# Moving the first two FFN pair sums of each group from the Vector engine to a new GpSimd stream

A Trainium2 kernel in raw Bass, reviewed for correctness before it was run.

## The reference

~~~python
import jax, jax.numpy as jnp
from jax import lax
import numpy as np
D_MODEL = 2048
BATCH = 1
SEQ = 256
DEPTH = 1
HEAD_DIM = 128
N_HEADS_DIL = 8
N_HEADS_FOX = 8
D_DIL = N_HEADS_DIL * HEAD_DIM
D_FOX = N_HEADS_FOX * HEAD_DIM
DIL_PATTERNS = ((128, 1), (512, 4), (2048, 16))
MAX_WINDOW = 2048
Q_BLOCK = 128
ROPE_THETA = 500000.0
ROPE_DIM = HEAD_DIM // 4
D_FF = 5632
NORM_EPS = 1e-6
IN_SPLITS = (D_DIL, D_DIL, D_DIL, D_FOX, D_FOX, D_FOX, N_HEADS_FOX, D_MODEL, D_MODEL)
IN_COLS = sum(IN_SPLITS)
kernel_name = "hybrid_dilated_fox_gated_macaron"
def rmsnorm(x, g):
    xf = x.astype(jnp.float32)
    y = xf * lax.rsqrt(jnp.mean(xf * xf, axis=-1, keepdims=True) + NORM_EPS)
    return (y * g.astype(jnp.float32)).astype(x.dtype)
def swiglu(x, w_gate, w_up, w_down):
    return (jax.nn.silu(x @ w_gate) * (x @ w_up)) @ w_down
def split_heads(t, n_heads):
    b, s, _ = t.shape
    return t.reshape(b, s, n_heads, HEAD_DIM).transpose(0, 2, 1, 3)
def merge_heads(t):
    b, h, s, d = t.shape
    return t.transpose(0, 2, 1, 3).reshape(b, s, h * d)
def partial_rope(t):
    s = t.shape[2]
    half = ROPE_DIM // 2
    pos = jnp.arange(s, dtype=jnp.float32)
    inv_freq = ROPE_THETA ** (-jnp.arange(0, ROPE_DIM, 2, dtype=jnp.float32) / ROPE_DIM)
    ang = pos[:, None] * inv_freq[None, :]
    cos, sin = jnp.cos(ang), jnp.sin(ang)
    rot = t[..., :ROPE_DIM].astype(jnp.float32)
    x1, x2 = rot[..., :half], rot[..., half:]
    rotated = jnp.concatenate([x1 * cos - x2 * sin, x2 * cos + x1 * sin], axis=-1)
    return jnp.concatenate([rotated.astype(t.dtype), t[..., ROPE_DIM:]], axis=-1)
def dilated_attention(q, k, v):
    b, h, s, dh = q.shape
    n_blocks = s // Q_BLOCK
    pad = ((0, 0), (0, 0), (MAX_WINDOW, 0), (0, 0))
    kp = jnp.pad(k, pad)
    vp = jnp.pad(v, pad)
    qb = q.reshape(b, h, n_blocks, Q_BLOCK, dh).transpose(2, 0, 1, 3, 4)
    def block(args):
        qblk, blk = args
        t0 = blk * Q_BLOCK
        nums, dens, maxs = [], [], []
        for w, d in DIL_PATTERNS:
            length = w + Q_BLOCK
            rows = length // d
            nq = Q_BLOCK // d
            start = t0 + MAX_WINDOW - w
            kr = lax.dynamic_slice_in_dim(kp, start, length, axis=2).reshape(b, h, rows, d, dh)
            vr = lax.dynamic_slice_in_dim(vp, start, length, axis=2).reshape(b, h, rows, d, dh)
            qr = qblk.reshape(b, h, nq, d, dh)
            sc = jnp.einsum('bhicd,bhrcd->bhcir', qr, kr, preferred_element_type=jnp.float32)
            r = jnp.arange(rows)
            ip = jnp.arange(nq)
            cc = jnp.arange(d)
            band = (r[None, :] >= ip[:, None]) & (r[None, :] <= ip[:, None] + w // d)
            valid = (t0 - w + r[None, :] * d + cc[:, None]) >= 0
            mask = band[None, :, :] & valid[:, None, :]
            sc = jnp.where(mask, sc, -jnp.inf)
            m = jnp.max(sc, axis=-1, keepdims=True)
            p = jnp.exp(sc - m)
            den = jnp.sum(p, axis=-1)
            num = jnp.einsum('bhcir,bhrcd->bhicd', p, vr.astype(jnp.float32))
            nums.append(num.reshape(b, h, Q_BLOCK, dh))
            dens.append(den.transpose(0, 1, 3, 2).reshape(b, h, Q_BLOCK))
            maxs.append(m[..., 0].transpose(0, 1, 3, 2).reshape(b, h, Q_BLOCK))
        num = jnp.stack(nums)
        den = jnp.stack(dens)
        mx = jnp.stack(maxs)
        wgt = jnp.exp(mx - jnp.max(mx, axis=0, keepdims=True))
        out = jnp.sum(num * wgt[..., None], axis=0) / jnp.sum(den * wgt, axis=0)[..., None]
        return out.astype(q.dtype)
    out = lax.map(block, (qb, jnp.arange(n_blocks)))
    return out.transpose(1, 2, 0, 3, 4).reshape(b, h, s, dh)
def forgetting_attention(q, k, v, log_f):
    b, h, s, dh = q.shape
    n_blocks = s // Q_BLOCK
    c = jnp.cumsum(log_f, axis=-1)
    qb = q.reshape(b, h, n_blocks, Q_BLOCK, dh).transpose(2, 0, 1, 3, 4)
    cb = c.reshape(b, h, n_blocks, Q_BLOCK).transpose(2, 0, 1, 3)
    kpos = jnp.arange(s)
    def block(args):
        qblk, cq, blk = args
        sc = jnp.einsum('bhqd,bhkd->bhqk', qblk, k, preferred_element_type=jnp.float32)
        sc = sc + cq[..., :, None] - c[:, :, None, :]
        qpos = blk * Q_BLOCK + jnp.arange(Q_BLOCK)
        sc = jnp.where(kpos[None, :] <= qpos[:, None], sc, -jnp.inf)
        p = jax.nn.softmax(sc, axis=-1)
        return jnp.einsum('bhqk,bhkd->bhqd', p.astype(v.dtype), v)
    out = lax.map(block, (qb, cb, jnp.arange(n_blocks)))
    return out.transpose(1, 2, 0, 3, 4).reshape(b, h, s, dh)
def setup_inputs(seed: int = 0) -> dict:
    key = jax.random.key(seed)
    ks = jax.random.split(key, 20)
    f32 = jnp.float32
    def w(k, shape, fan_in):
        return jax.random.normal(k, shape, f32) * fan_in ** -0.5
    def gain(k):
        return 1.0 + 0.02 * jax.random.normal(k, (DEPTH, D_MODEL), f32)
    return {
        "x": jax.random.normal(ks[0], (BATCH, SEQ, D_MODEL), f32),
        "ffn1_norm": gain(ks[1]),
        "ffn1_w_gate": w(ks[2], (DEPTH, D_MODEL, D_FF), D_MODEL),
        "ffn1_w_up": w(ks[3], (DEPTH, D_MODEL, D_FF), D_MODEL),
        "ffn1_w_down": w(ks[4], (DEPTH, D_FF, D_MODEL), D_FF),
        "mix_norm": gain(ks[5]),
        "w_in": w(ks[6], (DEPTH, D_MODEL, IN_COLS), D_MODEL),
        "b_forget": 4.0 + jax.random.normal(ks[7], (DEPTH, N_HEADS_FOX), f32),
        "b_gate_dil": 0.02 * jax.random.normal(ks[8], (DEPTH, D_MODEL), f32),
        "b_gate_fox": 0.02 * jax.random.normal(ks[9], (DEPTH, D_MODEL), f32),
        "w_proj_dil": w(ks[10], (DEPTH, D_DIL, D_MODEL), D_DIL),
        "w_proj_fox": w(ks[11], (DEPTH, D_FOX, D_MODEL), D_FOX),
        "w_out": w(ks[12], (DEPTH, D_MODEL, D_MODEL), D_MODEL),
        "ffn2_norm": gain(ks[13]),
        "ffn2_w_gate": w(ks[14], (DEPTH, D_MODEL, D_FF), D_MODEL),
        "ffn2_w_up": w(ks[15], (DEPTH, D_MODEL, D_FF), D_MODEL),
        "ffn2_w_down": w(ks[16], (DEPTH, D_FF, D_MODEL), D_FF),
        "final_norm": 1.0 + 0.02 * jax.random.normal(ks[17], (D_MODEL,), f32),
    }
def reference(x, ffn1_norm, ffn1_w_gate, ffn1_w_up, ffn1_w_down, mix_norm, w_in,
              b_forget, b_gate_dil, b_gate_fox, w_proj_dil, w_proj_fox, w_out,
              ffn2_norm, ffn2_w_gate, ffn2_w_up, ffn2_w_down, final_norm):
    split_points = list(np.cumsum(IN_SPLITS)[:-1])
    scale = HEAD_DIM ** -0.5
    for l in range(DEPTH):
        x = x + 0.5 * swiglu(rmsnorm(x, ffn1_norm[l]), ffn1_w_gate[l], ffn1_w_up[l], ffn1_w_down[l])
        h = rmsnorm(x, mix_norm[l])
        proj = h @ w_in[l]
        q_d, k_d, v_d, q_f, k_f, v_f, f_logit, g_d, g_f = jnp.split(proj, split_points, axis=-1)
        qa = partial_rope(split_heads(q_d, N_HEADS_DIL)) * scale
        ka = partial_rope(split_heads(k_d, N_HEADS_DIL))
        va = split_heads(v_d, N_HEADS_DIL)
        y_dil = merge_heads(dilated_attention(qa, ka, va))
        log_f = jax.nn.log_sigmoid((f_logit + b_forget[l]).astype(jnp.float32))
        log_f = log_f.transpose(0, 2, 1)
        qb_ = split_heads(q_f, N_HEADS_FOX) * scale
        kb_ = split_heads(k_f, N_HEADS_FOX)
        vb_ = split_heads(v_f, N_HEADS_FOX)
        y_fox = merge_heads(forgetting_attention(qb_, kb_, vb_, log_f))
        merged = (jax.nn.sigmoid(g_d + b_gate_dil[l]) * (y_dil @ w_proj_dil[l])
                  + jax.nn.sigmoid(g_f + b_gate_fox[l]) * (y_fox @ w_proj_fox[l]))
        x = x + merged @ w_out[l]
        x = x + 0.5 * swiglu(rmsnorm(x, ffn2_norm[l]), ffn2_w_gate[l], ffn2_w_up[l], ffn2_w_down[l])
    return rmsnorm(x, final_norm)
_drawn_inputs = setup_inputs
def setup_inputs(seed=0):
    import zlib
    import numpy as np
    out = dict(_drawn_inputs(seed))
    spreads = {}
    factors = {'ffn1_norm': 6.193,
     'mix_norm': 8.0,
     'b_gate_dil': 49.476,
     'b_gate_fox': 47.422,
     'ffn2_norm': 7.144,
     'final_norm': 7.996}
    for name, (base, spread) in spreads.items():
        noise = np.random.default_rng([zlib.crc32(name.encode()), seed]).standard_normal(out[name].shape)
        drawn = base * np.exp(spread * noise) if base else spread * noise
        out[name] = __import__('jax').numpy.asarray(drawn.astype(out[name].dtype))
    for name, factor in factors.items():
        out[name] = (out[name] * factor).astype(out[name].dtype)
    return out
~~~

## The kernel before

This version passed the check below.

Parts that the change does not touch are left out, as marked.

~~~python
import numpy as np
import concourse.bass as bass
from concourse import mybir
F32 = mybir.dt.float32
F32R = mybir.dt.float32r
BF16 = mybir.dt.bfloat16
ALU = mybir.AluOpType
ACT = mybir.ActivationFunctionType
AXIS_X = mybir.AxisListType.X
P = 128
SEQ = 256
TT = SEQ // P
D_MODEL = 2048
D_FF = 5632
HEADS = 8
D_MIX = HEADS * P
ROPE_DIM = P // 4
HALF = ROPE_DIM // 2
ROPE_THETA = 500000.0
PATTERNS = ((128, 1), (512, 4), (2048, 16))
EPS = 1e-6
SCALE = float(P) ** -0.5
MASKED = -1e30
CH = 512
KT = D_MODEL // P
CT = CH // P
NN = D_MODEL // CH
FF_CHUNKS = D_FF // CH
F_COL = 6 * D_MIX
G_COL = F_COL + HEADS
LOADS = 4
FFN_RING, MIX_RING = 6, 4
WIDE, HALF_W, DOWN = 8, 4, 8
FIRST, STEP = 2 * WIDE, 30
FIRST_LOADS, STEP_LOADS = FIRST // 2, 12
STEPS = FF_CHUNKS - 1
FFN_SLABS = FIRST + STEPS * STEP + DOWN
FFN_LOADS = FIRST_LOADS + STEPS * STEP_LOADS + DOWN // 2
MIX = FFN_SLABS
QKV_STEP = 3 * WIDE
FOX = MIX + 2 * QKV_STEP
MERGE = FOX + 2 * QKV_STEP
MERGE_FIRST = 2 * WIDE + 2 * HALF_W
MERGE_STEP = MERGE_FIRST + DOWN
MERGE_LAST = MERGE + MERGE_FIRST + (NN - 1) * MERGE_STEP
FFN2 = MERGE_LAST + DOWN
MIX_LOADS = (FFN2 - MIX) // 2
FFN_START = (0, FFN2)
FFN_LOAD = (0, FFN_LOADS + MIX_LOADS)
LAST = FIRST + STEPS * STEP
PAIRED = {0: 0, 11: 1}
DIRECT = {7: 0, 18: 2}
T3, T1, T2, T4 = 0, 1, 2, 3
S1, S2, S3, S4 = 0, 1, 2, 3
PAIR_SLABS = 7
PRODUCTS = (("sum", T3), ("sum", T1), ("gate", 1), ("sum", T4), ("gate", 0), ("sum", T2), ("up", 1))
SUMS = 8 * STEPS
FREE = (-6, -4, -2, 0, 5, 7, 9, 11, 16, 18, 20, 22)
GROUP_ORDER = (1, 0, 3, 2)
# ... lines 60 to 67 left out
C_ID, C_CUM, C_DIL, C_COS, C_SIN, C_TRI, C_END = 0, 128, 384, 640, 704, 768, 896
def constants():
# ... lines 70 to 78 left out
    for t in range(TT):
        ang = (t * P + p).astype(np.float32)[:, None] * inv_freq[None, :].astype(np.float32)
        at = t * ROPE_DIM
        c[:, C_COS + at:C_COS + at + ROPE_DIM] = np.tile(np.cos(ang), 2)
# ... lines 83 to 85 left out
class Place:
    def __init__(self, start, load, per=0, loads=0, i=None):
# ... lines 88 to 95 left out
        assert per % self.ring == 0
    def slab(self, offset):
        n = self.start + offset
        return n if self.i is None else self.i * self.per + n
    def slot(self, offset):
        return (self.start + offset - self.origin) % self.ring
    def landed(self, l):
        n = ((self.load + l) // LOADS + 1) * 16
        return n if self.i is None else self.i * (self.loads // LOADS * 16) + n
def mix_place(start, per=0, i=None):
    return Place(start, FFN_LOADS + (start - MIX) // 2, per, per // 2, i)
def first_place(f):
    return Place(FFN_START[f], FFN_LOAD[f])
def step_place(f, i=None):
    return Place(FFN_START[f] + FIRST, FFN_LOAD[f] + FIRST_LOADS, STEP, STEP_LOADS, i)
def final_step_place(f):
# ... lines 112 to 114 left out
def build(nc, x, ffn1_norm, ffn1_w_gate, ffn1_w_up, ffn1_w_down, mix_norm, w_in, b_forget,
# ... lines 116 to 127 left out
    def sb(name, shape, dt=F32):
        return nc.alloc_sbuf_tensor(name, shape, dt)
# ... lines 130 to 201 left out
    ps = nc.alloc_psum_tensor("ps", [P, 8, CH], F32)
    A, B, C, T = 0, 2, 4, 6
    SCORES, PROBS_T, QK_T, HEAD_OUT = 4, 5, 6, 7
    M1, M6, M7, M5, GATE, UP1, UP0 = 0, 1, 2, 3, 4, 6, 7
    DOWN_BANKS = (0, 2, 6, 4)
    FIRST_UP = 4
    PART_M1, PART_U3, PART_U2 = 0, 1, 2
    def slot_hi(place, offset):
        s = place.slot(offset)
        return w_hi[:, s] if s < MIX_RING else more_hi[:, s - MIX_RING]
    def slot_lo(place, offset):
        s = place.slot(offset)
        return w_lo[:, s] if s < MIX_RING else more_lo[:, s - MIX_RING]
    def raw_half(place, offset):
        return raw[:, offset // 2 % LOADS, offset % 2 * 2:offset % 2 * 2 + 2, :]
    def step_source(r):
        kind, g, o = step_slab(r)
        if kind == "down":
            l = STEP_LOADS - NN + o // 2
            return raw[:, l % LOADS, o % 2 * 2:o % 2 * 2 + 2, :], l
        if kind == "direct":
            l = 2 * GROUP_ORDER.index(g) + o // 2
            return raw[:, l % LOADS, o % 2 * 2:o % 2 * 2 + 2, :], l
        what, which = PRODUCTS[o]
        if what == "sum":
            return sums[:, which], None
        l = 4 * g + (what == "up")
        return raw[:, l % LOADS, which::2, :], l
    ident = tab[:, C_ID:C_ID + P]
    cum = tab[:, C_CUM:C_CUM + 2 * P]
    dil_bias = tab[:, C_DIL:C_DIL + 2 * P]
    def sem(name):
        return nc.alloc_semaphore(name)
    raw_landed = [sem(f"raw_landed{n}") for n in range(LOADS)]
    x_landed = [sem(f"x_landed{n}") for n in range(NN)]
    ident_landed = sem("ident_landed")
# ... lines 238 to 242 left out
    stored = sem("stored")
    summed = sem("summed")
    s_ready = sem("s_ready")
    s_hi = sem("s_hi")
# ... lines 247 to 249 left out
    hi_ready = sem("hi_ready")
    lo_ready = sem("lo_ready")
    slab_done = sem("slab_done")
    gains_raw = sem("gains_raw")
# ... lines 254 to 272 left out
    turned = sem("turned")
    qk_raw = sem("qk_raw")
    qk_out = sem("qk_out")
    f_split = sem("f_split")
    f_split_lo = sem("f_split_lo")
    ft_done = sem("ft_done")
    ft_copied = sem("ft_copied")
    f_done = sem("f_done")
    f_z_ready = sem("f_z_ready")
    f_abs_ready = sem("f_abs_ready")
    f_exp = sem("f_exp")
    f_soft_ready = sem("f_soft_ready")
    f_ready = sem("f_ready")
    f_neg_round = sem("f_neg_round")
    f_neg_split = sem("f_neg_split")
    tables_round = sem("tables_round")
    tables_split = sem("tables_split")
    scores = sem("scores")
    rowmax = sem("rowmax")
    exped = sem("exped")
    normed = sem("normed")
    pt_raw = sem("pt_raw")
    pt_copied = sem("pt_copied")
    head_out = sem("head_out")
    y_hi = sem("y_hi")
    y_lo = sem("y_lo")
    gate_pre = sem("gate_pre")
    gate_done = sem("gate_done")
    gated = sem("gated")
    gained = sem("gained")
    out_ready = [sem(f"out_ready{n}") for n in range(NN)]
    ADDED = {0: 1, "mix": 1 + FF_CHUNKS * NN, 1: 1 + (FF_CHUNKS + NN) * NN}
    ADDED_ALL = ADDED[1] + FF_CHUNKS * NN
    AT_BOUNDARY = (0, ADDED["mix"], ADDED[1], ADDED_ALL)
    COMBINED = 5
    HID = {0: 0, "mix": FF_CHUNKS * TT, 1: (FF_CHUNKS + NN) * TT}
    QK_TILES = 2 * 2 * TT
    QKV_TILES = 3 * 2 * TT
    DIL_SLOTS = {4 + 4 * s: s for s in range(HEADS + 2)}
    FOX_SLOTS = {2 * s: s for s in range(HEADS + 2)}
    block = nc.Block()
    with block:
        @block.sync
        def _(sp):
            sp.dma_start(gain_rows[0:KT, :], ffn1_norm.rearrange("l (k p) -> (l k) p", p=P))\
              .then_inc(gains_landed, 16)
            def load_x(n):
                sp.dma_start(xres[:, :, n * CH:(n + 1) * CH],
                             x_rows[:, :, n * CH:(n + 1) * CH]).then_inc(x_landed[n], 16)
            def load(place, offset, src):
                l = offset // 2
                if place.load + l >= LOADS:
                    sp.wait_ge(lo_ready, place.slab(offset - 2 * LOADS + 2))
                sp.dma_start(raw[:, l % LOADS], src).then_inc(raw_landed[l % LOADS], 16)
            def load_wide(place, offset, w, cols, k_tiles=KT):
                for kk in range(k_tiles // CT):
                    load(place, offset + 2 * kk, w[:, CT * kk:CT * (kk + 1), cols])
            def load_down(place, offset, w, k_tile):
                for n in range(NN):
                    load(place, offset + 2 * n, w[:, k_tile, n * CH:(n + 1) * CH])
            def load_step(place, l, src):
                sp.wait_ge(lo_ready, place.slab(FREE[l]))
                sp.dma_start(raw[:, l % LOADS], src).then_inc(raw_landed[l % LOADS], 16)
            def ffn(f):
                first = first_place(f)
                if f == 0:
                    load_x(0)
                    load_x(1)
                    for kk in range(NN):
                        load(first, 2 * kk, gate_w[0][:, CT * kk:CT * (kk + 1), 0:CH])
                        if kk + 2 < NN:
                            load_x(kk + 2)
                else:
                    load_wide(first, 0, gate_w[f], slice(0, CH))
                load_wide(first, WIDE, up_w[f], slice(0, CH))
                with sp.Fori(0, STEPS) as i:
                    place = step_place(f, i)
                    cols = bass.ds(i * CH + CH, CH)
                    for l, g in enumerate(GROUP_ORDER):
                        load_step(place, 2 * l, gate_w[f][:, CT * g:CT * (g + 1), cols])
                        load_step(place, 2 * l + 1, up_w[f][:, CT * g:CT * (g + 1), cols])
                    for n in range(NN):
                        load_step(place, 2 * NN + n, down_w[f][:, bass.ds(i * CT, CT), n * CH:(n + 1) * CH])
                load_down(last_place(f), 0, down_w[f], slice((FF_CHUNKS - 1) * CT, FF_CHUNKS * CT))
            ffn(0)
            with sp.Fori(0, 2) as i:
                place = mix_place(MIX, QKV_STEP, i)
                for part in range(3):
                    load_wide(place, part * WIDE, in_w, bass.ds(i * CH + part * D_MIX, CH))
            with sp.Fori(0, 2) as i:
                place = mix_place(FOX, QKV_STEP, i)
                for part in range(3):
                    load_wide(place, part * WIDE, in_w, bass.ds(i * CH + (3 + part) * D_MIX, CH))
            def merge(place, n, cols, proj_cols, gd_cols, gf_cols):
                if n is not None:
                    sp.wait_ge(gate_pre, n * (2 * TT))
                for g, b in enumerate((b_gate_dil, b_gate_fox)):
# ... lines 370 to 375 left out
            merge(mix_place(MERGE), None, slice(0, CH), slice(0, CH), slice(G_COL, G_COL + CH),
                  slice(G_COL + D_MODEL, G_COL + D_MODEL + CH))
            with sp.Fori(0, NN - 1) as i:
                place = mix_place(MERGE + MERGE_FIRST, MERGE_STEP, i)
                cols = bass.ds(i * CH + CH, CH)
# ... lines 381 to 397 left out
        def down_banks(n):
            return A if n % 2 == 0 else C
        def tiles(ap):
            return ap.rearrange("p (k c) -> p k c", c=P)
        @block.tensor
        def _(pe):
            def pe_loop(n):
                return nc.Fori(0, n, engines=(mybir.EngineType.PE,), hint_back_edge=True)
            def slab(place, offset, banks, lhs, k0, first, last):
                hi_w, lo_w = slot_hi(place, offset), slot_lo(place, offset)
                pe.wait_ge(lo_ready, place.slab(offset + 1))
                for j in range(2):
                    for t in range(TT):
# ... lines 411 to 417 left out
            def product(place, offset, bank, lhs, first, last):
                hi_w, lo_w = slot_hi(place, offset), slot_lo(place, offset)
                pe.wait_ge(lo_ready, place.slab(offset + 1))
                acc = ps[:, bank, :]
                for j in range(2):
# ... lines 423 to 433 left out
            def wide(place, offset, banks, o):
                slab(place, offset + o, (banks, banks + 1), of_x, 2 * o, o == 0, o == WIDE - 1)
            def wide_all(place, offset, banks):
                for o in range(WIDE):
                    wide(place, offset, banks, o)
            def transpose_x(b, n):
                for t in range(TT):
                    if b == 0:
                        pe.wait_ge(x_landed[n], 16)
                    else:
                        pe.wait_ge(added, AT_BOUNDARY[b] - (NN - n) + 1)
                    if n > 0:
# ... lines 446 to 541 left out
            def direct_up(place, offset, k0, first, last):
                hi_w, lo_w = slot_hi(place, offset), slot_lo(place, offset)
                pe.wait_ge(lo_ready, place.slab(offset + 1))
                for j in range(2):
                    for t, bank in ((0, UP0), (1, UP1)):
# ... lines 547 to 712 left out
        def _(act):
# ... lines 714 to 717 left out
            def round_slab(place, offset):
                if offset % 2 == 0:
                    act.wait_ge(raw_landed[offset // 2 % LOADS], place.landed(offset // 2))
                n = place.start + offset
                if place.origin <= n < place.origin + MIX_RING and n >= MIX:
                    act.wait_ge(slab_done, n - (5 if place.origin == MIX else MIX_RING - 1))
                elif n >= place.origin + place.ring:
                    act.wait_ge(slab_done, place.slab(offset - place.ring + 1))
                nc.scalar.activation(slot_hi(place, offset), raw_half(place, offset),
                                     ACT.Copy).then_inc(hi_ready, 1)
            def round_step(place, offset, count):
# ... lines 729 to 731 left out
                if l is None:
                    act.wait_ge(summed, count + 8 * q + 4 * g + (T3, T1, T2, T4).index(PRODUCTS[o][1]) + 1)
                else:
                    act.wait_ge(raw_landed[l % LOADS], place.landed(STEP_LOADS * q + l))
                act.wait_ge(slab_done, place.slab(offset - FFN_RING + 1))
                nc.scalar.activation(slot_hi(place, offset), src, ACT.Copy).then_inc(hi_ready, 1)
            def round_pairs(f, g):
# ... lines 739 to 792 left out
            def ffn(f, b):
                first = first_place(f)
                count = f * SUMS
                for o in range(FIRST):
# ... lines 797 to 815 left out
                    if o == WIDE - 1:
                        act.wait_ge(slab_done, first.slab(WIDE))
                        silu(ps[:, A:A + TT], b)
                def step(place, i, last):
                    merged = (i + f * STEPS) * COMBINED
                    for o in range(STEP):
                        if not last or o + FFN_RING < STEP:
                            round_step(place, o + FFN_RING, i * 8 + count)
                        else:
                            round_slab(last_place(f), o + FFN_RING - STEP)
                        if o == 2:
                            round_tokens(i * TT + HID[f], 0, T)
                        if o == 5:
                            round_tokens(i * TT + HID[f], 1, T)
                        if o == 16:
                            act.wait_ge(slab_done, place.slab(16))
                            nc.scalar.activation(partial[:, PART_M1], ps[:, M1], ACT.Copy)\
                              .then_inc(m1_copied, 1)
                        if o == 21:
                            act.wait_ge(combined, merged + 4)
                            silu(chunk_buf, b)
                        if last and o == STEP - DOWN + 4:
                            round_hidden(i * TT + HID[f] + TT, last_hi, A)
                with act.Fori(0, STEPS - 1) as i:
                    step(step_place(f, i), i, False)
                step(final_step_place(f), STEPS - 1, True)
                last_down(last_place(f), mix_place(MIX) if f == 0 else None, b + 1)
            round_x(0, 0)
            round_x(0, 1)
# ... lines 845 to 851 left out
            def evacuate(place, offset, part, banks, v_cols):
                act.wait_ge(rstd_ready, 2)
                act.wait_ge(slab_done, place.slab(offset))
                for t in range(TT):
                    dst = chunk_buf[:, t] if part < 2 else v_sb[:, t, v_cols]
                    factor = (rstd_q if part == 0 else rstd)[:, t:t + 1]
                    nc.scalar.activation(dst, ps[:, banks + t], ACT.Copy, scale=factor)\
                      .then_inc(evac, 1)
            def copy_qk(part, heads, t, count):
                act.wait_ge(qk_raw, count + 1)
                nc.scalar.activation((qT, kT)[part][:, heads, tokens(t)], tiles(ps[:, QK_T]),
                                     ACT.Copy).then_inc(qk_out, 1)
            with act.Fori(0, 2) as i:
                place = mix_place(MIX, QKV_STEP, i)
                for part, banks in enumerate((A, B, C)):
# ... lines 867 to 891 left out
            for c in range(6):
                half, part = divmod(c, 3)
                for o in range(WIDE):
# ... lines 895 to 908 left out
                    if o == WIDE - 1:
                        evacuate(place, e + 1, part, A if c % 2 == 0 else B,
                                 slice(D_MIX + half * CH, D_MIX + (half + 1) * CH))
            def sigmoids(g, count):
                for t in range(TT):
                    act.wait_ge(gate_pre, count + t + 1)
                    nc.scalar.activation(gate_buf[:, g, t], gate_buf[:, g, t], ACT.Sigmoid)\
                      .then_inc(gate_done, 1)
            place = mix_place(MERGE)
            for e in range(MERGE_FIRST):
                if e in FOX_SLOTS:
                    attend(FOX_SLOTS[e], HEADS)
                round_slab(place, e + MIX_RING)
                if e in (WIDE - 1, 2 * WIDE - 1):
                    sigmoids(e // WIDE, e // WIDE * TT)
            def merge(place, i, last):
                for o in range(MERGE_STEP):
                    round_slab(place, o + MIX_RING)
                    if o == WIDE - 1:
                        round_hidden(i * TT + HID["mix"])
                    if o in (WIDE - 1, 2 * WIDE - 1):
                        sigmoids(o // WIDE, i * (2 * TT) + (2 + o // WIDE) * TT)
                    if last and o == MERGE_FIRST + 3:
                        round_hidden(i * TT + HID["mix"] + TT, last_hi)
            with act.Fori(0, NN - 2) as i:
                merge(mix_place(MERGE + MERGE_FIRST, MERGE_STEP, i), i, False)
            merge(mix_place(MERGE_LAST - MERGE_STEP), NN - 2, True)
            last_down(mix_place(MERGE_LAST), first_place(1), 2)
            ffn(1, 2)
            take_root(3)
            act.wait_ge(rstd_ready, 4)
            for n in range(NN):
                act.wait_ge(gained, (n + 1) * TT)
                nc.scalar.activation(y_gain[:, 1, chunk(n)], y_gain[:, 1, chunk(n)], ACT.Copy,
                                     scale=rstd[:, 1:2]).then_inc(out_ready[n], 1)
        @block.vector
        def _(dve):
            chain = [0]
            def link(done):
                chain[0] += 1
                done.then_inc(small, 1)
                dve.wait_ge(small, chain[0])
            def split_slab(place, offset):
                dve.wait_ge(hi_ready, place.slab(offset + 1))
                nc.vector.tensor_tensor(slot_lo(place, offset), raw_half(place, offset),
                                        slot_hi(place, offset).bitcast(F32), ALU.subtract).then_inc(lo_ready, 1)
            def early_sums(place, q, g):
                gate, up = 0, 1
                dve.wait_ge(raw_landed[up], place.landed(STEP_LOADS * q + 4 * g + up))
                nc.vector.tensor_tensor(sums[:, T3], raw[:, up, 1::2, :], raw[:, up, 0::2, :],
                                        ALU.subtract).then_inc(summed, 1)
                dve.wait_ge(raw_landed[gate], place.landed(STEP_LOADS * q + 4 * g + gate))
                nc.vector.tensor_tensor(sums[:, T1], raw[:, up, 0::2, :], raw[:, gate, 0::2, :],
                                        ALU.subtract).then_inc(summed, 1)
            def split_step(place, offset, count, final=False):
                q, r = divmod(offset, STEP)
                if r in (10, STEP - 1) and not (final and r == STEP - 1):
                    early_sums(place, *((q, 1) if r == 10 else (q + 1, 0)))
                kind, g, o = step_slab(r)
                dve.wait_ge(hi_ready, place.slab(offset + 1))
                nc.vector.tensor_tensor(slot_lo(place, offset), step_source(r)[0],
                                        slot_hi(place, offset).bitcast(F32), ALU.subtract).then_inc(lo_ready, 1)
                if kind == "paired" and o in (0, 1):
                    done, gate = count + 8 * q + 4 * g, 0
                    if o == 0:
                        dve.wait_ge(summed, done + 1)
                        nc.vector.tensor_tensor(sums[:, T2], sums[:, T3], raw[:, gate, 0::2, :],
                                                ALU.add).then_inc(summed, 1)
                    else:
                        dve.wait_ge(summed, done + 3)
                        nc.vector.tensor_tensor(sums[:, T4], raw[:, gate, 1::2, :], sums[:, T2],
                                                ALU.subtract).then_inc(summed, 1)
            def sum_pairs(f, g):
                x0, x1 = (tiles(hidden[:, t]) for t in range(TT))
                link(nc.vector.tensor_tensor(pair_sums[:, S1], x1[:, 0::2], x1[:, 1::2], ALU.add))
                nc.vector.tensor_tensor(pair_sums[:, S3], x0[:, 0::2], x1[:, 0::2], ALU.subtract)
                link(nc.vector.tensor_tensor(pair_sums[:, S2], pair_sums[:, S1], x0[:, 0::2], ALU.subtract))
                nc.vector.tensor_tensor(pair_sums[:, S4], x0[:, 1::2], pair_sums[:, S2],
                                        ALU.subtract).then_inc(s_ready, 1)
                dve.wait_ge(s_ready, 2 * f + g + 1)
            def split_pairs(f, g):
                dve.wait_ge(s_hi, 2 * f + g + 1)
                nc.vector.tensor_tensor(pair_lo[:, :, 2 * g:2 * g + 2], pair_sums[:, :, :, :],
                                        pair_hi[:, :, 2 * g:2 * g + 2].bitcast(F32), ALU.subtract)\
                  .then_inc(s_lo, 1)
            def scale_x(b, n):
                for t in range(TT):
                    dve.wait_ge(xt_raw, (b * NN + n) * TT + t + 1)
                    if n > 0:
                        dve.wait_ge(xt_lo, (b * NN + n - 1) * TT + t + 1)
                    gain = gains[:, b * KT + n * CT:b * KT + (n + 1) * CT]
                    nc.vector.tensor_tensor(tiles(hidden[:, t]), tiles(ps[:, T + t]),
                                            gain.unsqueeze(2).broadcast_to([P, CT, P]),
                                            ALU.mult).then_inc(xt_scaled, 1)
                for t in range(TT):
                    dve.wait_ge(xt_hi, (b * NN + n) * TT + t + 1)
                    at = xT_hi[:, n * CT:(n + 1) * CT, tokens(t)]
                    nc.vector.tensor_tensor(xT_lo[:, n * CT:(n + 1) * CT, tokens(t)], tiles(hidden[:, t]),
                                            at.bitcast(F32), ALU.subtract).then_inc(xt_lo, 1)
            def take_mean(b):
                dve.wait_ge(squared, (b + 1) * NN * TT)
# ... lines 1010 to 1021 left out
            def split_tokens(count, t, bank, lo=hT_lo, hi=hT_hi):
                dve.wait_ge(ht_hi, count + t + 1)
                nc.vector.tensor_tensor(lo[:, :, tokens(t)], tiles(ps[:, bank]),
                                        hi[:, :, tokens(t)].bitcast(F32), ALU.subtract)\
                  .then_inc(ht_lo, 1)
            def split_hidden(count, lo=hT_lo, hi=hT_hi, banks=T):
                dve.wait_ge(hidden_ready, count + TT)
                for t in range(TT):
                    split_tokens(count, t, banks + t, lo, hi)
            def multiply_up(up, silu_count):
                for t in range(TT):
                    dve.wait_ge(silu_done, silu_count + t + 1)
                    nc.vector.scalar_tensor_tensor(hidden[:, t], up[t], rstd[:, t:t + 1],
                                                   chunk_buf[:, t], ALU.mult, ALU.mult)\
                      .then_inc(hidden_ready, 1)
            def add_down(place, offset, n, banks, factor):
                dve.wait_ge(slab_done, place.slab(offset))
                nc.vector.scalar_tensor_tensor(xres[:, :, chunk(n)], ps[:, banks:banks + TT], factor,
                                               xres[:, :, chunk(n)], ALU.mult, ALU.add)\
                  .then_inc(added, 1)
            def last_down(place, following, b, factor):
                for o in range(DOWN):
                    if o + place.ring < DOWN:
                        split_slab(place, o + place.ring)
                    elif following is not None and o < DOWN - 2:
                        split_slab(following, o + place.ring - DOWN)
                    if o % 2 == 1:
                        n = o // 2
                        add_down(place, o + 1, n, down_banks(n), factor)
                        if b == 2 and n == NN - 1:
                            sum_pairs(1, 0)
                        if b < 3 and o > 1:
                            scale_x(b, n - 1)
                        if b == 2 and n == NN - 1:
                            split_pairs(1, 0)
                        if b == 3:
                            dve.wait_ge(final_gain_landed, 16)
                            dve.wait_ge(added, AT_BOUNDARY[b] - (NN - n) + 1)
                            for t in range(TT):
                                nc.vector.tensor_tensor(y_gain[:, t, chunk(n)], xres[:, t, chunk(n)],
                                                        final_gain[:, chunk(n)], ALU.mult)\
                                  .then_inc(gained, 1)
                if b == 1:
                    scale_x(1, NN - 1)
                if b == 2:
                    for m in range(2, FFN_RING):
                        split_slab(following, m)
            def ffn(f, b):
                first = first_place(f)
                silu, count = f * FF_CHUNKS * TT, f * SUMS
                for o in range(FIRST):
                    m = o + FFN_RING
                    if m < FIRST:
                        if m == FIRST - 1:
                            early_sums(step_place(f), 0, 0)
                        split_slab(first, m)
                    else:
                        split_step(step_place(f), m - FIRST, count)
                    if b == 0 and o == 0:
                        split_pairs(0, 0)
                    if b == 0 and o in (1, 3):
                        scale_x(0, (o + 3) // 2)
                    if b > 0 and o == 1:
                        scale_x(b, NN - 1)
                    if o == WIDE - 3:
                        sum_pairs(f, 1)
                    if o == WIDE - 2:
                        split_pairs(f, 1)
                    if b == 0 and o == FIRST - 1:
                        dve.wait_ge(f_split, 1)
                        nc.vector.tensor_tensor(f_lo[:, :, :], f_raw[:, :, :], f_hi[:, :, :].bitcast(F32),
                                                ALU.subtract).then_inc(f_split_lo, 1)
                        dve.wait_ge(table_landed, 16)
                        for dst, src in ((dil_hi, dil_bias), (ident_r, ident), (cum_r, cum),
                                         (ident_b, ident), (tri_b, tab[:, C_TRI:C_TRI + P])):
                            nc.vector.tensor_copy(dst[:, :], src).then_inc(tables_round, 1)
                        dve.wait_ge(tables_round, 5)
                        nc.vector.tensor_tensor(dil_lo[:, :], dil_bias, dil_hi[:, :].bitcast(F32),
                                                ALU.subtract).then_inc(tables_split, 1)
                    if o == NN:
                        take_mean(b)
                        take_rstd(b)
                    if o == FIRST - 1:
                        dve.wait_ge(slab_done, first.slab(FIRST))
                        multiply_up([ps[:, FIRST_UP + t] for t in range(TT)], silu)
                def step(place, i, last):
                    hid, merged = i * TT + HID[f], (i + f * STEPS) * COMBINED
                    u3, u2 = partial[:, PART_U3], partial[:, PART_U2]
                    for o in range(STEP):
                        if not last or o + FFN_RING < STEP:
                            split_step(place, o + FFN_RING, i * 8 + count, last)
                        else:
                            split_slab(last_place(f), o + FFN_RING - STEP)
                        if o == 2:
                            split_tokens(hid, 0, T)
                        if o == 5:
                            split_tokens(hid, 1, T)
                        if o == 17:
                            dve.wait_ge(slab_done, place.slab(17))
                            dve.wait_ge(m1_copied, i + (f * STEPS + 1))
                            nc.vector.tensor_tensor(u2, ps[:, M6], partial[:, PART_M1],
                                                    ALU.add).then_inc(combined, 1)
# ... lines 1124 to 1132 left out
                        if o == 20:
                            dve.wait_ge(slab_done, place.slab(20))
                            nc.vector.tensor_tensor(chunk_buf[:, :, :], ps[:, GATE:GATE + TT],
                                                    partial[:, PART_M1:PART_U3 + 1], ALU.add)\
                              .then_inc(combined, 1)
                        if o == 22:
                            dve.wait_ge(slab_done, place.slab(22))
                            dve.wait_ge(combined, merged + 3)
                            nc.vector.tensor_tensor(up_sums[:, :, :], ps[:, UP1:UP1 + TT],
                                                    up_sums[:, :, :], ALU.add).then_inc(combined, 1)
                            dve.wait_ge(combined, merged + 5)
                            multiply_up([up_sums[:, 1 - t] for t in range(TT)], i * TT + (silu + TT))
                        if o > STEP - DOWN and o % 2 == 1:
                            n = (o - (STEP - DOWN)) // 2
                            add_down(place, o + 1, n, DOWN_BANKS[n], 0.5)
                        if last and o == STEP - DOWN + 4:
                            split_hidden(hid + TT, last_lo, last_hi, A)
                with dve.Fori(0, STEPS - 1) as i:
                    step(step_place(f, i), i, False)
                step(final_step_place(f), STEPS - 1, True)
                last_down(last_place(f), mix_place(MIX) if f == 0 else None, b + 1, 0.5)
            nc.vector.memset(inv_denom[:, :], 0.0).then_inc(added, 1)
            dve.wait_ge(gains_raw, 1)
# ... lines 1156 to 1167 left out
            def rotate(count, turn):
# ... lines 1169 to 1179 left out
                nc.vector.tensor_tensor(heads[:, :, :, HALF:ROPE_DIM], rope_a[:, :, :, HALF:ROPE_DIM],
                                        rope_b[:, :, :, 0:HALF], ALU.add).then_inc(rotated, 1)
            with dve.Fori(0, 2) as i:
                place = mix_place(MIX, QKV_STEP, i)
                for o in range(QKV_STEP):
# ... lines 1185 to 1188 left out
            def attend(s, h0):
                if s >= 2:
                    h = h0 + s - 2
                    dve.wait_ge(y_hi, h + 1)
                    nc.vector.tensor_tensor(yT_lo[:, h], ps[:, HEAD_OUT, 0:SEQ], yT_hi[:, h].bitcast(F32),
                                            ALU.subtract).then_inc(y_lo, 1)
                if s < HEADS:
                    h = h0 + s
# ... lines 1197 to 1207 left out
            for e in range(2 * QKV_STEP):
# ... lines 1209 to 1217 left out
                if e == 2:
# ... lines 1219 to 1225 left out
                    nc.vector.tensor_tensor(f_neg_lo[:, :, :], f_neg[:, :, :], f_neg_hi[:, :, :].bitcast(F32),
                                            ALU.subtract).then_inc(f_neg_split, 1)
                if e in DIL_SLOTS:
                    attend(DIL_SLOTS[e], 0)
                if e - 1 in DIL_SLOTS and DIL_SLOTS[e - 1] < HEADS:
                    normalise(DIL_SLOTS[e - 1])
            def gate_logits(place, offset, g, banks, landed):
                dve.wait_ge(gate_bias_landed, landed)
                dve.wait_ge(slab_done, place.slab(offset))
                for t in range(TT):
                    nc.vector.scalar_tensor_tensor(gate_buf[:, g, t], ps[:, banks + t], rstd[:, t:t + 1],
                                                   gate_bias[:, g], ALU.mult, ALU.add).then_inc(gate_pre, 1)
            def gate_projection(place, offset, g, banks, count):
                dve.wait_ge(slab_done, place.slab(offset))
                dve.wait_ge(gate_done, count)
                for t in range(TT):
# ... lines 1242 to 1293 left out
_INS = ["x", "ffn1_norm", "ffn1_w_gate", "ffn1_w_up", "ffn1_w_down", "mix_norm", "w_in", "b_forget",
        "b_gate_dil", "b_gate_fox", "w_proj_dil", "w_proj_fox", "w_out", "ffn2_norm", "ffn2_w_gate",
        "ffn2_w_up", "ffn2_w_down", "final_norm"]
def kernel(**inputs):
# ... lines 1298 to 1301 left out
    for name in _INS:
        a = np.ascontiguousarray(inputs[name])
        arrays[f"in_{name}"] = a
        args.append(nc.dram_tensor(f"in_{name}", a.shape, mybir.dt.from_np(a.dtype),
                                   kind="ExternalInput").ap())
    args.append(nc.dram_tensor("out_y", (1, SEQ, D_MODEL), F32, kind="ExternalOutput").ap())
# ... lines 1308 to 1311 left out
~~~

## The change

Each paired FFN group needs four weight combinations (T3, T1, T2, T4) built from the raw gate and up slabs before ACT rounds them. The change takes the first two, which depend only on landed weights, off the busy Vector engine and gives them to the idle GpSimd engine. GpSimd runs one loop per FFN over all ten steps, waits on `lo_ready` until the old sums are free and on `raw_landed` for the new weights, then increments `summed` as before. The Vector engine keeps T2 and T4, and the `summed` numbering stays at four per group.

~~~diff
--- before.py
+++ after.py
@@ -311,8 +311,25 @@
     DIL_SLOTS = {4 + 4 * s: s for s in range(HEADS + 2)}
     FOX_SLOTS = {2 * s: s for s in range(HEADS + 2)}
     block = nc.Block()
     with block:
+        @block.gpsimd
+        def _(pool):
+            gate, up = 0, 1
+            for f in range(2):
+                with pool.Fori(0, STEPS) as i:
+                    place = step_place(f, i)
+                    for g in range(2):
+                        if g == 0:
+                            pool.wait_ge(lo_ready, place.slab(-6))
+                        else:
+                            pool.wait_ge(lo_ready, place.slab(6))
+                        pool.wait_ge(raw_landed[up], place.landed(4 * g + up))
+                        nc.gpsimd.tensor_tensor(sums[:, T3], raw[:, up, 1::2, :], raw[:, up, 0::2, :],
+                                                ALU.subtract).then_inc(summed, 1)
+                        pool.wait_ge(raw_landed[gate], place.landed(4 * g + gate))
+                        nc.gpsimd.tensor_tensor(sums[:, T1], raw[:, up, 0::2, :], raw[:, gate, 0::2, :],
+                                                ALU.subtract).then_inc(summed, 1)
         @block.sync
         def _(sp):
             sp.dma_start(gain_rows[0:KT, :], ffn1_norm.rearrange("l (k p) -> (l k) p", p=P))\
               .then_inc(gains_landed, 16)
@@ -951,20 +968,10 @@
             def split_slab(place, offset):
                 dve.wait_ge(hi_ready, place.slab(offset + 1))
                 nc.vector.tensor_tensor(slot_lo(place, offset), raw_half(place, offset),
                                         slot_hi(place, offset).bitcast(F32), ALU.subtract).then_inc(lo_ready, 1)
-            def early_sums(place, q, g):
-                gate, up = 0, 1
-                dve.wait_ge(raw_landed[up], place.landed(STEP_LOADS * q + 4 * g + up))
-                nc.vector.tensor_tensor(sums[:, T3], raw[:, up, 1::2, :], raw[:, up, 0::2, :],
-                                        ALU.subtract).then_inc(summed, 1)
-                dve.wait_ge(raw_landed[gate], place.landed(STEP_LOADS * q + 4 * g + gate))
-                nc.vector.tensor_tensor(sums[:, T1], raw[:, up, 0::2, :], raw[:, gate, 0::2, :],
-                                        ALU.subtract).then_inc(summed, 1)
             def split_step(place, offset, count, final=False):
                 q, r = divmod(offset, STEP)
-                if r in (10, STEP - 1) and not (final and r == STEP - 1):
-                    early_sums(place, *((q, 1) if r == 10 else (q + 1, 0)))
                 kind, g, o = step_slab(r)
                 dve.wait_ge(hi_ready, place.slab(offset + 1))
                 nc.vector.tensor_tensor(slot_lo(place, offset), step_source(r)[0],
                                         slot_hi(place, offset).bitcast(F32), ALU.subtract).then_inc(lo_ready, 1)
@@ -1071,10 +1078,8 @@
                 silu, count = f * FF_CHUNKS * TT, f * SUMS
                 for o in range(FIRST):
                     m = o + FFN_RING
                     if m < FIRST:
-                        if m == FIRST - 1:
-                            early_sums(step_place(f), 0, 0)
                         split_slab(first, m)
                     else:
                         split_step(step_place(f), m - FIRST, count)
                     if b == 0 and o == 0:
~~~

## The check

The check is the build for the chip, then a run in the instruction-level simulator with its race detector on. The run must end, and the outputs must be finite and agree with the reference within bounds. The ways it can end:

A. it passes
B. a data race: two accesses to the same memory (SBUF, PSUM or DRAM) that nothing orders, a PSUM bank conflict among them
C. a semaphore race: a wait that different increments can meet, or an increment or clear that is not ordered with a wait and can change what the wait sees
D. deadlock or hang: instructions wait on each other for ever, whether the build finds the cycle, the simulator stops, or the run times out
E. NaN or inf turns up in an output or on the way
F. wrong values: finite, but they differ from the reference by more than the check allows
G. a read of memory that was never written or still holds another tile's data, or an access out of bounds
H. the build refuses the kernel: no space, an operand or instruction that the hardware rules do not allow, or a check of the builder such as low-precision accumulation
I. the chip stops the program with an error

## The review, before the run

**`summed` (least trust).** DVE used to make all four increments in program order: T3, T1, T2, T4. Now GpSimd makes T3 and T1 and DVE makes T2 and T4, on the same semaphore, and ACT still decodes a position from the count: `count + 8 * q + 4 * g + (T3, T1, T2, T4).index(...) + 1`.

Take f=0, i=0, g=0, with the count starting at 0.
- ACT needs `summed >= 1` for product 0 (T3). Only T3 can supply that.
- ACT needs `summed >= 2` for product 1 (T1).
- DVE splits product 0 after `hi_ready`, then runs `dve.wait_ge(summed, done + 1)` and issues T2, which increments `summed`.

T2's chain is T3, ACT round of product 0, DVE split of product 0, T2. T1 is nowhere in it. The `hi_ready` wait that would imply T1 belongs to the split of product 1, which comes after T2 in DVE's stream. T1 and T2 are therefore concurrent. The count 2 can be T3+T1 or T3+T2, and in the second case ACT reads `sums[:, T1]` while GpSimd is still writing it. The same holds for all 40 groups (2 FFNs, 10 steps, 2 groups).

Likely timing hides it. Each operand is 1024 fp32 elements per partition. By the Trainium skill's GPSIMD Engine Reference, a two-input GpSimd op takes about 2.6 cycles per element, so T1 ends roughly 2.2 µs after T3. The ACT copy takes about 1.0 µs, and the split and T2 about 1.2 µs each, so T2 lands near 3.5 µs. Values would probably be right, but timing is not an order, and the race detector is on. Waiting for `done + 2` before T2, or a separate semaphore for GpSimd, would close it.

**Other `summed` waits.** T4's `done + 3` needs T3, T1 and T2 together, so it is unambiguous. ACT's `done + 4` and `done + 3` are too. Totals match: 4 per group, 8 per step, 80 per FFN, equal to `SUMS`.

**Carry-over between groups.** For g=1 GpSimd waits `place.slab(6)`, meaning splits 0..5 are done. That includes product 3 (T4, rounded after `done + 4`) and product 5 (T2). All four earlier increments and every read of the old sums are then behind it. For g=0, `slab(-6)` means splits through offset 23 of the previous step are done, past paired products 11..17. Safe.

**`raw` reuse.** Load 4 overwrites the gate slot after `FREE[4] = 5`, and load 5 the up slot after `FREE[5] = 7`. Both follow split 3, which needs T4, whose `done + 3` wait needs T1. GpSimd's reads of both slots are finished by then. Safe.

**`raw_landed`.** `place.landed(4 * g + up)` gives loads 1 and 5, and the gate gives loads 0 and 4, at 48 per trip (12 loads, 4 slots, 16 each). This matches the former DVE expressions. Only one DMA per slot is in flight.

**Deadlock.** T3 and T1 for g=1 need loads 4 and 5, which need lo counts 5 and 7. Those slabs depend only on g=0 sums. The first wait, `lo_ready >= 10`, is met by the FIRST slabs. No cycle.

**Trip counts.** GpSimd runs `STEPS` = 10 trips at base `step_place(f, i)`. ACT and DVE run nine trips plus the final step. The removed calls also made 20 early pairs per FFN.

**Build and operands.** All operands are SBUF slices that DVE used with the same shapes. No PSUM operand reaches GpSimd, and slices and strides are unchanged. `sums` slots are written before being read, apart from the T1 ambiguity.

**Numerics.** The same fp32 subtractions, so no new error source.

The same ambiguity could surface as a data race on `sums[:, T1]`, but its root is the semaphore, and a check on increments should name that first.

Chances: A 9%, B 13%, C 71%, D 2%, E 1%, F 1%, G 1%, H 2%, I 0%.

Forecast: C

## The result

The version failed with a semaphore race.

~~~text
SemaphoreRace: DVE (I-7749) increments semaphore 115:summed from 2 to 3 and is not ordered after Activation (I-5974)'s wait for it >= 2, which can be met by Pool (I-84) (incremented it to 2) and also by this update: on hardware the wait may pass after either.
~~~

## The repair

A later version passed the same check. Against the failing version:

~~~diff
--- before.py
+++ after.py
@@ -48,19 +48,19 @@
 FFN_START = (0, FFN2)
 FFN_LOAD = (0, FFN_LOADS + MIX_LOADS)
 LAST = FIRST + STEPS * STEP
 PAIRED = {0: 0, 11: 1}
 DIRECT = {7: 0, 18: 2}
 T3, T1, T2, T4 = 0, 1, 2, 3
 S1, S2, S3, S4 = 0, 1, 2, 3
 PAIR_SLABS = 7
 PRODUCTS = (("sum", T3), ("sum", T1), ("gate", 1), ("sum", T4), ("gate", 0), ("sum", T2), ("up", 1))
-SUMS = 8 * STEPS
+SUMS = 4 * STEPS
 FREE = (-6, -4, -2, 0, 5, 7, 9, 11, 16, 18, 20, 22)
 GROUP_ORDER = (1, 0, 3, 2)
 def step_slab(r):
     for first, g in PAIRED.items():
         if first <= r < first + PAIR_SLABS:
             return "paired", g, r - first
     for first, g in DIRECT.items():
         if first <= r < first + 4:
             return "direct", g, r - first
@@ -235,18 +235,19 @@
     raw_landed = [sem(f"raw_landed{n}") for n in range(LOADS)]
     x_landed = [sem(f"x_landed{n}") for n in range(NN)]
     ident_landed = sem("ident_landed")
     table_landed = sem("table_landed")
     gains_landed = sem("gains_landed")
     forget_landed = sem("forget_landed")
     gate_bias_landed = sem("gate_bias_landed")
     final_gain_landed = sem("final_gain_landed")
     stored = sem("stored")
+    early_summed = sem("early_summed")
     summed = sem("summed")
     s_ready = sem("s_ready")
     s_hi = sem("s_hi")
     s_lo = sem("s_lo")
     m1_copied = sem("m1_copied")
     combined = sem("combined")
     hi_ready = sem("hi_ready")
     lo_ready = sem("lo_ready")
     slab_done = sem("slab_done")
@@ -319,22 +320,22 @@
                 with pool.Fori(0, STEPS) as i:
                     place = step_place(f, i)
                     for g in range(2):
                         if g == 0:
                             pool.wait_ge(lo_ready, place.slab(-6))
                         else:
                             pool.wait_ge(lo_ready, place.slab(6))
                         pool.wait_ge(raw_landed[up], place.landed(4 * g + up))
                         nc.gpsimd.tensor_tensor(sums[:, T3], raw[:, up, 1::2, :], raw[:, up, 0::2, :],
-                                                ALU.subtract).then_inc(summed, 1)
+                                                ALU.subtract).then_inc(early_summed, 1)
                         pool.wait_ge(raw_landed[gate], place.landed(4 * g + gate))
                         nc.gpsimd.tensor_tensor(sums[:, T1], raw[:, up, 0::2, :], raw[:, gate, 0::2, :],
-                                                ALU.subtract).then_inc(summed, 1)
+                                                ALU.subtract).then_inc(early_summed, 1)
         @block.sync
         def _(sp):
             sp.dma_start(gain_rows[0:KT, :], ffn1_norm.rearrange("l (k p) -> (l k) p", p=P))\
               .then_inc(gains_landed, 16)
             def load_x(n):
                 sp.dma_start(xres[:, :, n * CH:(n + 1) * CH],
                              x_rows[:, :, n * CH:(n + 1) * CH]).then_inc(x_landed[n], 16)
             def load(place, offset, src):
                 l = offset // 2
@@ -741,19 +742,20 @@
                 elif n >= place.origin + place.ring:
                     act.wait_ge(slab_done, place.slab(offset - place.ring + 1))
                 nc.scalar.activation(slot_hi(place, offset), raw_half(place, offset),
                                      ACT.Copy).then_inc(hi_ready, 1)
             def round_step(place, offset, count):
                 q, r = divmod(offset, STEP)
                 kind, g, o = step_slab(r)
                 src, l = step_source(r)
                 if l is None:
-                    act.wait_ge(summed, count + 8 * q + 4 * g + (T3, T1, T2, T4).index(PRODUCTS[o][1]) + 1)
+                    made = early_summed if PRODUCTS[o][1] in (T3, T1) else summed
+                    act.wait_ge(made, count + 4 * q + 2 * g + (T3, T1, T2, T4).index(PRODUCTS[o][1]) % 2 + 1)
                 else:
                     act.wait_ge(raw_landed[l % LOADS], place.landed(STEP_LOADS * q + l))
                 act.wait_ge(slab_done, place.slab(offset - FFN_RING + 1))
                 nc.scalar.activation(slot_hi(place, offset), src, ACT.Copy).then_inc(hi_ready, 1)
             def round_pairs(f, g):
                 act.wait_ge(s_ready, 2 * f + g + 1)
                 nc.scalar.activation(pair_hi[:, :, 2 * g:2 * g + 2], pair_sums[:, :, :, :],
                                      ACT.Copy).then_inc(s_hi, 1)
             def round_x(b, n):
@@ -831,19 +833,19 @@
                     if o == NN:
                         take_root(b)
                     if o == WIDE - 1:
                         act.wait_ge(slab_done, first.slab(WIDE))
                         silu(ps[:, A:A + TT], b)
                 def step(place, i, last):
                     merged = (i + f * STEPS) * COMBINED
                     for o in range(STEP):
                         if not last or o + FFN_RING < STEP:
-                            round_step(place, o + FFN_RING, i * 8 + count)
+                            round_step(place, o + FFN_RING, i * 4 + count)
                         else:
                             round_slab(last_place(f), o + FFN_RING - STEP)
                         if o == 2:
                             round_tokens(i * TT + HID[f], 0, T)
                         if o == 5:
                             round_tokens(i * TT + HID[f], 1, T)
                         if o == 16:
                             act.wait_ge(slab_done, place.slab(16))
                             nc.scalar.activation(partial[:, PART_M1], ps[:, M1], ACT.Copy)\
@@ -970,25 +972,25 @@
                 nc.vector.tensor_tensor(slot_lo(place, offset), raw_half(place, offset),
                                         slot_hi(place, offset).bitcast(F32), ALU.subtract).then_inc(lo_ready, 1)
             def split_step(place, offset, count, final=False):
                 q, r = divmod(offset, STEP)
                 kind, g, o = step_slab(r)
                 dve.wait_ge(hi_ready, place.slab(offset + 1))
                 nc.vector.tensor_tensor(slot_lo(place, offset), step_source(r)[0],
                                         slot_hi(place, offset).bitcast(F32), ALU.subtract).then_inc(lo_ready, 1)
                 if kind == "paired" and o in (0, 1):
-                    done, gate = count + 8 * q + 4 * g, 0
+                    done, gate = count + 4 * q + 2 * g, 0
                     if o == 0:
-                        dve.wait_ge(summed, done + 1)
+                        dve.wait_ge(early_summed, done + 1)
                         nc.vector.tensor_tensor(sums[:, T2], sums[:, T3], raw[:, gate, 0::2, :],
                                                 ALU.add).then_inc(summed, 1)
                     else:
-                        dve.wait_ge(summed, done + 3)
+                        dve.wait_ge(summed, done + 1)
                         nc.vector.tensor_tensor(sums[:, T4], raw[:, gate, 1::2, :], sums[:, T2],
                                                 ALU.subtract).then_inc(summed, 1)
             def sum_pairs(f, g):
                 x0, x1 = (tiles(hidden[:, t]) for t in range(TT))
                 link(nc.vector.tensor_tensor(pair_sums[:, S1], x1[:, 0::2], x1[:, 1::2], ALU.add))
                 nc.vector.tensor_tensor(pair_sums[:, S3], x0[:, 0::2], x1[:, 0::2], ALU.subtract)
                 link(nc.vector.tensor_tensor(pair_sums[:, S2], pair_sums[:, S1], x0[:, 0::2], ALU.subtract))
                 nc.vector.tensor_tensor(pair_sums[:, S4], x0[:, 1::2], pair_sums[:, S2],
                                         ALU.subtract).then_inc(s_ready, 1)
@@ -1108,19 +1110,19 @@
                         take_rstd(b)
                     if o == FIRST - 1:
                         dve.wait_ge(slab_done, first.slab(FIRST))
                         multiply_up([ps[:, FIRST_UP + t] for t in range(TT)], silu)
                 def step(place, i, last):
                     hid, merged = i * TT + HID[f], (i + f * STEPS) * COMBINED
                     u3, u2 = partial[:, PART_U3], partial[:, PART_U2]
                     for o in range(STEP):
                         if not last or o + FFN_RING < STEP:
-                            split_step(place, o + FFN_RING, i * 8 + count, last)
+                            split_step(place, o + FFN_RING, i * 4 + count, last)
                         else:
                             split_slab(last_place(f), o + FFN_RING - STEP)
                         if o == 2:
                             split_tokens(hid, 0, T)
                         if o == 5:
                             split_tokens(hid, 1, T)
                         if o == 17:
                             dve.wait_ge(slab_done, place.slab(17))
                             dve.wait_ge(m1_copied, i + (f * STEPS + 1))
~~~

## Which parts matter

Each of these was run through the same check:

- the repair without its part at lines 57 to 57 (from `SUMS = 8 * STEPS`) of the failing version: deadlocked ("DeadlockException: Deadlock detected! / simulate(): machine quiescent with 25 timeline(s) still parked — deadlock: /   core 0 I-118: parked on SemWait { wait: SyncWait { sync_type: semaphore, id: 123, ant_name: Some("lo_ready"), wait_mode: sem_ge_reg, wait_value: None, wait_reg: Some("Pool_tmp_114") }, receive_overhead_ns: 8 }")
- the repair without its part at lines 328 to 750 (from `ALU.subtract).then_inc(summed, 1)`) of the failing version: deadlocked ("DeadlockException: Deadlock detected! / simulate(): machine quiescent with 29 timeline(s) still parked — deadlock: /   core 0 I-1043: parked on DeviceAcquire { device: Engine { engine: PE, component: WAIT_STAGE }, role: OTHER, parts: DeviceParts { mask: 65535, mode: 0 } }")
- the repair without its part at lines 840 to 840 (from `round_step(place, o + FFN_RING, i * 8 + count)`) of the failing version: deadlocked ("DeadlockException: Deadlock detected! / simulate(): machine quiescent with 6 timeline(s) still parked — deadlock: /   core 0 I-1149: parked on SemWait { wait: SyncWait { sync_type: semaphore, id: 141, ant_name: Some("ht_lo"), wait_mode: sem_ge_reg, wait_value: None, wait_reg: Some("PE_tmp_1058") }, receive_overhead_ns: 12 }")
- the repair without its part at lines 979 to 981 (from `done, gate = count + 8 * q + 4 * g, 0`) of the failing version: deadlocked ("DeadlockException: Deadlock detected! / simulate(): machine quiescent with 29 timeline(s) still parked — deadlock: /   core 0 I-1043: parked on DeviceAcquire { device: Engine { engine: PE, component: WAIT_STAGE }, role: OTHER, parts: DeviceParts { mask: 65535, mode: 0 } }")
- the repair without its part at lines 985 to 1117 (from `dve.wait_ge(summed, done + 3)`) of the failing version: deadlocked ("DeadlockException: Deadlock detected! / simulate(): machine quiescent with 25 timeline(s) still parked — deadlock: /   core 0 I-1054: parked on DeviceAcquire { device: Engine { engine: PE, component: WAIT_STAGE }, role: OTHER, parts: DeviceParts { mask: 65535, mode: 0 } }")
- only the part of the repair at lines 57 to 57 (from `SUMS = 8 * STEPS`) of the failing version: failed with a semaphore race, as before

## Why

The fault is that two engines increment one counting semaphore, and a wait decodes a single sum from the total.

In the failing version GpSimd makes T3 and T1, each ending in `ALU.subtract).then_inc(summed, 1)`. DVE still makes T2 and T4 and increments the same `summed`. ACT waits for `count + 8 * q + 4 * g + (T3, T1, T2, T4).index(PRODUCTS[o][1]) + 1`. That presumes the order T3, T1, T2, T4, which held while DVE made all four.

Take the first group of FFN 0, where `count`, `q` and `g` are 0. ACT rounds product 0 (T3) after `summed >= 1` and product 1 (T1) after `summed >= 2`. In code order, DVE splits offset 0 after the `hi_ready` of product 0, then executes `dve.wait_ge(summed, done + 1)`, then issues T2.

Nothing before T2 waits for T1, or for ACT's wait for T1. The split that would imply both, offset 1, comes after T2. So the count 2 can mean T3 and T1, or T3 and T2.

The message shows this group. Pool took `summed` to 2 (T1) and DVE took it from 2 to 3 (T2). T2's increment is not ordered after ACT's `>= 2`, which it could also have met. The simulated order was the intended one; only its guarantee was missing. The same lines recur for every group, but the run stopped at the first report.

The repair adds `early_summed`. Only GpSimd increments it (T3, T1), and only DVE increments `summed` (T2, T4). ACT picks the semaphore with `made = early_summed if PRODUCTS[o][1] in (T3, T1) else summed`. The wait for T1 can then be met only by the second increment of one engine's own sequence. T2 cannot raise that count. This cures the ambiguity; it does not merely silence the check.

The remaining edits move T2's wait to `early_summed` and renumber. Each semaphore now gets two counts per group, four per step and `SUMS = 4 * STEPS` = 40 per FFN. The partial runs show that the counts must move together:
- Without the new `SUMS`, ACT in FFN 2 asks for at least 81. GpSimd has reached 42 after that FFN's first group. It then stands at its later wait on `lo_ready`, which needs splits that depend on ACT.
- Without lines 328 to 750, nothing increments `early_summed`, and DVE waits for it to reach 1.
- Without line 840, ACT in trip `i` = 1 asks for 11 at group 1, where 7 is right. GpSimd stops at 8, waiting for splits behind that round.
- Without lines 979 to 981, the first T2 waits for `summed >= 1`, which only T2 itself could supply.
- Without lines 985 to 1117, the first T4 waits for 3 when `summed` holds 1.

With `SUMS` alone the race is as before, because `count` is 0 in FFN 0 either way.

A smaller repair would make T2 wait for `done + 2` on the shared semaphore. T1's increment would then precede T2's in every order (not run).

One point is unsettled. T2 also reads `raw[:, gate, 0::2, :]`, and its printed waits cover T3 but not the gate landing. The same holds in the repair, which passed. The gate load is issued before the up load on the same queue, which may be why the check passed, but no run isolates this. The Trainium skill's page "DMA: Bandwidth & Descriptors" says that sharing a queue is no substitute for waiting on the completion semaphore. Making T2 wait for T1's count (`done + 2`) would also order this read, since T1 waits for the gate landing (not run).

## On a chip

The fault could do harm: if T3 and T2 finish before T1, ACT can round `sums[:, T1]` while GpSimd is still writing it, and the products can be wrong without an error. This rests on the code; no chip run is shown, and the review's estimated durations favour T1 finishing first. The Trainium skill's page "SBUF — State Buffer" makes that margin uncertain, since of a Vector instruction with two SBUF inputs and a GpSimd instruction that reads SBUF, the one that starts second is blocked until the first has finished.

## The review in hindsight

The review was right, and the deciding step was "T1 is nowhere in it." It listed what precedes T2 on DVE, found only T3, and concluded that the count 2 could be T3+T1 or T3+T2. The tool named that same wait and that same increment, in the first group.

It also correctly put the semaphore ahead of the data race that would follow on `sums[:, T1]`. Its suggested separate semaphore is the repair that passed.

Two side steps were thin. "T2 lands near 3.5 µs" adds up isolated durations for ACT and DVE and sets them against one for GpSimd. The DVE splits have two SBUF inputs and T1 reads SBUF, so T1 may be blocked, and "Values would probably be right" has less support than it appears.

The `raw_landed` paragraph checks only GpSimd's waits. The deleted `early_sums` also held DVE's printed wait for the gate slab, and T2 on DVE still reads that slab. The review should have asked what now orders that read. The repaired version passed with the same waits there, so this did not affect the forecast.

## What to carry to other kernels

When work moves from one engine to another, look at every semaphore it increments. If two engines now increment one semaphore and a wait reads a position from the total, list what precedes each increment on its own engine and ask whether another set of increments can reach the same count. Giving each producer its own semaphore removes this ambiguity between producers, but every wait, base, stride and total must be moved together: here, five incomplete versions of the repair each deadlocked.
